# A change to a kernel

A Trainium2 kernel in raw Bass. Each change is traced through the code before it is run; then its result is given, and at the end why.

## The inputs

From the reference program:

~~~python
D_MODEL = 1024
BATCH = 1
SEQ = 256
DEPTH = 1
CTX_LEN = 256
GRID_W = 64
D_MIX = D_MODEL
RW_WIDTH = D_MIX // 2
RW_HEAD = 64
RW_HEADS = RW_WIDTH // RW_HEAD
DECAY_LORA = 64
AAA_LORA = 64
MLA_WIDTH = D_MIX - RW_WIDTH
MLA_HEADS = 8
QK_NOPE = 64
QK_ROPE = 32
QK_DIM = QK_NOPE + QK_ROPE
V_HEAD = MLA_WIDTH // MLA_HEADS
Q_LORA = 384
KV_LORA = 256
AXIS_DIM = QK_ROPE // 2
ROPE_THETA = 10000.0
Q_BLOCK = 128
NORM_EPS = 1e-6
LNX_EPS = 64e-5
ATTN_SCALE = QK_DIM ** -0.5
N_SHIFT = 3 * RW_WIDTH + 2 * DECAY_LORA + 2 * AAA_LORA
MLA_LAT = Q_LORA + KV_LORA + QK_ROPE
D_IN = N_SHIFT + RW_WIDTH + MLA_LAT + MLA_WIDTH
SPLITS = (N_SHIFT, N_SHIFT + RW_WIDTH, N_SHIFT + RW_WIDTH + MLA_LAT)
DEPTH_2 = 2
CHUNK = 64
N_META = 16
N_HEADS = 8
N_KV_HEADS = 2
HEAD_DIM = 128
KV_GROUP = N_HEADS // N_KV_HEADS
ATTN_WIDTH = N_HEADS * HEAD_DIM
IDX_HEADS = 8
IDX_DIM = 64
TOPK_MAX = 256
Q_BLOCK_2 = 64
RNN_WIDTH = D_MODEL
RNN_BLOCKS = 8
RNN_BLOCK_DIM = RNN_WIDTH // RNN_BLOCKS
def setup_inputs(seed=0):
    out = dict(first_inputs(seed))
    for name, value in second_inputs(seed + 1).items():
        if name != "x":
            out[name + "_2"] = value
    return out
def setup_inputs(seed=0):
    import zlib
    import numpy as np
    out = dict(_drawn_inputs(seed))
    spreads = {}
    factors = {'rw_w2': 7.85,
     'rw_a0': 3.393,
     'rw_kk': 3.256,
     'rw_ka': 3.158,
     'rw_lnx_g': 2.97,
     'rw_lnx_b': 4.525,
     'mla_q_norm_g': 8.0,
     'mla_kv_norm_g': 5.397,
     'mix_norm_g_2': 2.793,
     'q_norm_g_2': 8.0,
     'k_norm_g_2': 8.0,
     'rnn_ba_2': 8.0,
     'rnn_bx_2': 8.0,
     'conv_dw_b_2': 4.258,
     'conv_ln_g_2': 6.856,
     'conv_ln_b_2': 6.216,
     'ffn_norm_g_2': 4.344}
    for name, (base, spread) in spreads.items():
        noise = np.random.default_rng([zlib.crc32(name.encode()), seed]).standard_normal(out[name].shape)
        drawn = base * np.exp(spread * noise) if base else spread * noise
        out[name] = jnp.asarray(drawn.astype(out[name].dtype))
    for name, factor in factors.items():
        out[name] = (out[name] * factor).astype(out[name].dtype)
    return out
~~~

## The kernel

This version passes the check below. Parts that the changes do not touch are left out, as marked.

~~~python
from contextlib import ExitStack
import numpy as np
import concourse.bass as bass
from concourse import mybir
F32 = mybir.dt.float32
ALU = mybir.AluOpType
ACT = mybir.ActivationFunctionType
AX_X = mybir.AxisListType.X
P = 128
D = 1024
KD = D // P
TX = 256
T1 = 2 * TX
META = 16
T2 = TX + META
EPS = 1e-6
LNX_EPS = 64e-5
CH = 64
NCH = T1 // CH
MLA_SCALE = 96 ** -0.5
DECAY = float(np.exp(-0.5))
ATT_SCALE = P ** -0.5
IDX_SCALE = 512 ** -0.5
TOPK = 64
BIG = 1e30
TAKEN = -3e38
LAYERS = 2
FT = 22
# ... lines 29 to 36 stand in the diff
    0, 2, 3, 11, 15, 16, 17, 21, 25, 26, 38, 42, 46, 50, 54, 76, 87)
LSTREAM = [*range(3), *range(13, 21), *range(3, 13), *range(22, 26), 21, *range(26, 87)]
QI_M, KI_M, CV_M, Q_M, K_M, V_M, XR_M, YG_M, GA_M, GT_M, END_M = (
    0, 4, 5, 21, 29, 31, 33, 41, 49, 65, 89)
QT = [(0, META), (META, P), (META + P, P)]
KT = [(0, P), (P, P), (2 * P, T2 - 2 * P)]
KEYS = [META, META + P, T2]
SEEN = [(0, META), (META + 64, META + P), (META + 192, T2)]
def key_tiles(t):
    return [(at, min(n, KEYS[t] - at)) for at, n in KT if at < KEYS[t]]
CONST0 = [("ident", 128), ("ones", 128)]
CONST1 = [("blk", 128), ("perm32", 32), ("mcos", TX), ("msin", TX), ("mask", 256),
          ("lev", 384), ("restart", T1)]
CONST2 = [("perm128", 128), ("perm64", 128), ("cosa", T2), ("sina", T2), ("cosi", T2), ("sini", T2),
          ("adm", 3 * T2)]
PARAM1 = [("norm_g", 8), ("ada_b", 24), ("c", 16), ("mu", 28), ("w0", 8), ("a0", 8), ("kk", 4), ("ka", 4),
# ... lines 53 to 66 left out
def along(ap, n):
    return ap.unsqueeze(2).broadcast_to((ap.shape[0], ap.shape[1], n))
def build(nc, x_h, const0_h, const1_h, const2_h, param1_h, param2_h, meta_h, w1_h, w2_h, out_h):
    with ExitStack() as ctx:
        def sb(name, shape):
            return ctx.enter_context(nc.sbuf_tensor(name, shape, F32))
        def sem(name):
            return ctx.enter_context(nc.semaphore(name))
        PS = ctx.enter_context(nc.psum_tensor("PS", [P, 8, 512], F32))
        ring = sb("ring", [P, RING, SLOT])
# ... lines 77 to 81 left out
        smalls = sb("smalls", [P, 256])
# ... lines 83 to 89 left out
        def cut(base, *shape):
            n = int(np.prod(shape))
            assert base + n <= ARENA, (base, n)
            return shaped(arena[:, base:base + n], *shape)
        def small(base, *shape):
            n = int(np.prod(shape))
            assert base + n <= 256, (base, n)
            return shaped(smalls[:, base:base + n], *shape)
# ... lines 98 to 100 left out
        ident, ones = const(c0, CONST0, "ident"), const(c0, CONST0, "ones")
# ... lines 102 to 109 left out
        norm_g, ada_b = const(par, PARAM1, "norm_g"), const(par, PARAM1, "ada_b")
        c_in, mu = const(par, PARAM1, "c"), const(par, PARAM1, "mu", 2, 14)
        w0, a0 = const(par, PARAM1, "w0", 2, 4), const(par, PARAM1, "a0", 2, 4)
        kk_g, ka, rk = const(par, PARAM1, "kk"), const(par, PARAM1, "ka"), const(par, PARAM1, "rk")
        lnx_g, lnx_b = const(par, PARAM1, "lnx_g"), const(par, PARAM1, "lnx_b")
        mq_g, mkv_g, final_g = (const(par, PARAM1, n) for n in ("q_g", "kv_g", "final_g"))
        XT = cut(0, KD, T1)
        KK = XT[:, :, 0:TX]
        REST = cut(4096, 11, TX)
        KVL = cut(6912, 3, T1)
        HT = cut(24832, KD, T1)
        ROWS = cut(33024, 24 * P)
        SQ1 = cut(12544, KD, T1)
        RS1 = cut(8448, T1)
        SH = cut(8448, 14, T1)
        BON = cut(8448 + 12 * T1, 4, TX)
# ... lines 126 to 131 stand in the diff
        DT, GATES = cut(33024, 2, 4, 512), (cut(37120, 4, T1), cut(28928, 4, T1))
        WDIAG = cut(28928, 2, 4, P)
        TA, TB = (cut(33024 + i * 2048, 4, T1) for i in range(2))
        QM, KM, VM = cut(24832, 8, TX), cut(26880, 8, T1), cut(30976, 4, 512)
        PTM, PM, MT1 = cut(37120, 2, 4, TX), cut(10496, 4, 512), cut(10496, 3, 512)
        LSQ, LSK = cut(28928, 3, TX), cut(29696, 2, T1)
        lent = ring[:, :, :].rearrange("p a b -> p (a b)")
        def lend(i, *shape):
            return shaped(lent[:, 512 * i:512 * i + int(np.prod(shape))], *shape)
        VU = lend(0, NCH, 4, 2, CH)
        XL = [lend(at, 2, 4, CH) for at in range(8, 12)] + [cut(38144, 2, 4, CH)]
        ZW = lend(12, 2, 2, 2, 4, CH)
        AS, RH, P1 = cut(11520, 2, 4, CH), cut(12032, 2, 4, CH), cut(38656, 2, 2 * CH)
        BKN = cut(24832, 2, 2, 4, 128)
        MKA, MRB, MRK = cut(26880, 2, 2, 4, CH), cut(27904, 2, 2, 4, CH), cut(28928, 2, 2, 4, CH)
        ST, SP = cut(29952, 2, 2, 4, CH), cut(7424, 2, 4, CH)
# ... lines 148 to 154 stand in the diff
        adm = const(cst, CONST2, "adm", 3, T2)
        q2 = [{n: const(par2[:, l, :], PARAM2, n) for n, _ in PARAM2} for l in range(LAYERS)]
        conv_w = [const(par2[:, l, :], PARAM2, "conv_w", KD, 4) for l in range(LAYERS)]
        dw_w = [const(par2[:, l, :], PARAM2, "dw_w", KD, 31) for l in range(LAYERS)]
        NT = cut(0, KD, T2)
        AT = cut(0, KD, T2)
        QIb = cut(2176, 4, T2)
        KIb = cut(3264, T2)
        Qb = cut(3536, KD, T2)
        Kb = cut(5712, 2, T2)
        Vb = cut(6256, 3, 256)
        XR = cut(7024, KD, T2 + 3)
        YG = cut(9224, KD, T2)
        CVA = cut(11400, KD, T2 + 30)
        CVG = cut(13816, KD, T2)
        GT = cut(15992, 24, T2)
# ... lines 171 to 179 left out
        GH = U4
        DEC = cut(7024, KD, T2)
        RSF, MIX, COSR, SINR, SQS, SQF = (RS2[:, i, :] for i in range(1, 7))
        MG = RG
        MTB = IG
        SG = cut(22520, 2, T2)
        KSW = SG[:, 0, :]
        WI, M8 = small(0, 2, 8), small(16, 8)
        WT, VR = TQ[64:72, 3, :], SB[:, 0:2, :]
        NM, SM, RSM = small(24, 4), small(28, 4), small(32, 4)
        CF, NCF, L1, L2, L3, L4 = (small(40 + 8 * i, 8) for i in range(6))
        EPSB = small(96, 1)
        CSQ = cut(11400, KD, T2)
        CSUM = TQ[:, 1:3, :]
        consts_in, consts1_in, params_in, x_in = (
            sem("consts_in"), sem("consts1_in"), sem("params_in"), sem("x_in"))
# ... lines 196 to 204 stand in the diff
        mq_made, mq_kept, mk_made, mk_kept, mv_made, mv_kept = (
            sem("mq_made"), sem("mq_kept"), sem("mk_made"), sem("mk_kept"), sem("mv_made"), sem("mv_kept"))
        swap_made, roped = sem("swap_made"), sem("roped")
        ms_made, ms_max, ms_exp, mp_ready, mpt_made, mpt_kept, mo_made, mo_kept = (
            sem("ms_made"), sem("ms_max"), sem("ms_exp"), sem("mp_ready"), sem("mpt_made"),
            sem("mpt_kept"), sem("mo_made"), sem("mo_kept"))
        shifted, tanh_ready, bias_ready, lora_made, lora_kept = (
            sem("shifted"), sem("tanh_ready"), sem("bias_ready"), sem("lora_made"), sem("lora_kept"))
        dir_ready, gates_scaled = sem("dir_ready"), sem("gates_scaled")
        kk_sq, kk_sums, kk_var, kk_root = sem("kk_sq"), sem("kk_sums"), sem("kk_var"), sem("kk_root")
        pool_keys = sem("pool_keys")
        keys_ready, bon_in, bon_sums = sem("keys_ready"), sem("bon_in"), sem("bon_sums")
        steps_over, vt_made, vt_kept = sem("steps_over"), sem("vt_made"), sem("vt_kept")
        zeroed = [sem(f"zeroed{i}") for i in range(66)]
        SCAN_COUNTS = dict(
            a_made=NCH, a_kept=NCH, first_masked=NCH, first_ready=NCH, b_made=NCH, b_kept=NCH, t_made=NCH, t_kept=NCH, xl_ready=5 * NCH, z_ready=4 * NCH,
# ... lines 221 to 225 left out
        pn_in, pn_mean, pn_sq, pn_var, pn_root, rw_ready = (
            sem("pn_in"), sem("pn_mean"), sem("pn_sq"), sem("pn_var"), sem("pn_root"), sem("rw_ready"))
        x1_made, x1_kept = sem("x1_made"), sem("x1_kept")
        fn_sq, fn_sums, fn_root = sem("fn_sq"), sem("fn_sums"), sem("fn_root")
        def weights(n, *shape):
            return shaped(ring[:, n % RING, 0:int(np.prod(shape))], *shape)
        def slot_wait(pe, n):
            pe.wait_ge(slot_in[n % RING], 16 * (n // RING + 1))
        def halves(h):
            return slice(64 * h, 64 * h + 64)
# ... lines 236 to 242 left out
        for i in range(14):
            WIN_TILES.append((P, T1, USH[:, i % 4, :], ACT.Copy))
        for i in range(4):
            WIN_TILES.append((P, TX, REST[:, i, :], ACT.Silu))
        for i in range(3):
            WIN_TILES.append((P, TX, REST[:, 4 + i, :], ACT.Copy))
        for i in range(2):
            WIN_TILES.append((P, T1, KVL[:, i, :], ACT.Copy))
        WIN_TILES.append((32, T1, KVL[64:96, 2, :], ACT.Copy))
        for i in range(4):
            WIN_TILES.append((P, TX, REST[:, 7 + i, :], ACT.Silu))
        def keep_mla(act, j):
# ... lines 255 to 258 left out
            nc.scalar.activation(PTM[:, h % 2, :, P * t:P * t + P],
                                 PS[:, 6 + j % 2, :].rearrange("p (s q) -> p s q", s=4),
                                 ACT.Copy).then_inc(mpt_kept, 1)
# ... lines 262 to 279 left out
        consts2_in, params2_in, fm_ready, fn_added, mix_in, h_made = (
            sem("consts2_in"), sem("params2_in"), sem("fm_ready"), sem("fn_added"), sem("mix_in"), sem("h_made"))
        out_in = sem("out_in")
# ... lines 283 to 286 left out
            prob=6, pt_made=6, pt_kept=6, o_made=8, o_kept=8, conv_sum_in=1, conv_sum=1, conv_cent=1, conv_sq=1, conv_sq_in=1,
            conv_sq_sum=1, conv_root=1, conv_normed=1, conv_out=1, br_made=32, br_kept=32, merged=1, gate_made=FT,
            gate_kept=FT, up_made=FT, up_kept=FT, down_used=FT // 2, down_made=KD, h_added=KD)
        L = dict(zip(LAYER_COUNTS, zeroed))
        BASE = [{name: l * n + (SPENT[i] if i < len(SPENT) else 0) for i, (name, n) in enumerate(LAYER_COUNTS.items())}
                for l in range(LAYERS)]
        def slot_of(l, n):
            return R1 + l * N2 + n
        def lslot(l, n, *shape):
            return shaped(ring[:, slot_of(l, n) % RING, :], *shape)
        def lslot_wait(pe, l, n):
            pe.wait_ge(slot_in[slot_of(l, n) % RING], 16 * (slot_of(l, n) // RING + 1))
        def first_token(l):
            return META if l == LAYERS - 1 else 0
        def rounds(l):
            return [(t, g) for t in range(3) for g in range(2) if t or l < LAYERS - 1]
# ... lines 303 to 310 stand in the diff
                sp.wait_ge(x1_made, 2 * (n - WO1) + 2)
            else:
                l, i = divmod(n - R1, N2)
                B = BASE[l]
                for first, last, tile in ((QI_S, KW_S, QI_M), (CV_S, GA_S, CV_M), (GT_S, OR_S, GT_M)):
                    if first <= i < last:
                        sp.wait_ge(L["made"], B["made"] + tile + 2 * (i - first) + 2)
                for one, tile in ((KW_S, CV_M), (GA_S, GT_M)):
                    if i == one:
                        sp.wait_ge(L["made"], B["made"] + tile)
                if OR_S <= i < FF_S:
                    sp.wait_ge(L["br_made"], B["br_made"] + 2 * (i - OR_S) + 2)
                elif FF_S <= i < DN_S:
                    sp.wait_ge(L["up_made"], B["up_made"] + 2 * ((i - FF_S) // 2) + 2)
                elif i >= DN_S:
                    sp.wait_ge(L["down_used"], B["down_used"] + i - DN_S + 1)
        def sync_layers(sp):
            for n in range(R1, R1 + LAYERS * N2):
                slot_free(sp, n - RING)
                sp.dma_start(ring[:, n % RING, :], w2_h[(n - R1) // N2, LSTREAM[(n - R1) % N2]]).then_inc(slot_in[n % RING], 16)
            for f in range(0, KD, 2):
                sp.wait_ge(L["h_added"], BASE[LAYERS - 1]["h_added"] + f + 2)
                sp.dma_start(out_h[:, f:f + 2, :], H[:, f:f + 2, META:T2]).then_inc(out_in, 16)
            sp.wait_ge(out_in, 16 * KD // 2)
        def tensor_layers(pe, l):
            mm = nc.tensor.matmul
            B, NW = BASE[l], slice(0, T2)
            NQ = slice(first_token(l), T2)
            def sum_parts(src, bank, nw, done):
                mm(PS[:, bank, nw], ones, src[:, nw], start=True, stop=True).then_inc(done, 1)
            def norm_sums(nth, bank, nw):
                pe.wait_ge(L["added"], B["added"] + nth + 1)
                sum_parts(SQS, bank, nw, L["sums"])
# ... lines 344 to 355 left out
            for m in range(4):
# ... lines 357 to 364 left out
                if m == 0 and l == 0:
                    pe.wait_ge(fn_added, 1)
                    sum_parts(SQF, 4, slice(META, T2), fn_sums)
# ... lines 368 to 376 left out
            for i in range(8):
                if i == 1:
                    pe.wait_ge(L["kept"], B["kept"] + KI_M + 1)
                    for t in range(2):
                        last = nc.tensor.transpose(PS[:, 4, 8 * t:8 * t + 8], WT[:, META + P * t:META + P * t + P],
                                                   ident[64:72, 64:72])
                    last.then_inc(L["wi_made"], 1)
                if 2 <= i < 6:
                    t, g = divmod(i - 2, 2)
                    nk = slice(0, KEYS[t + 1])
# ... lines 387 to 403 left out
            for i in range(4):
                if i == 3:
                    pe.wait_ge(L["qk_read"], B["qk_read"] + 3)
                    pe.wait_ge(L["kept"], B["kept"] + V_M + 2)
                    for t, (at, n) in enumerate(KT):
                        for g in range(2):
                            last = nc.tensor.transpose(PS[0:n, 4 + t, P * g:P * g + P], VR[:, g, at:at + n], ident)
# ... lines 411 to 433 left out
            for r, (t, g) in enumerate(R):
# ... lines 435 to 443 left out
                for j in range(4):
                    for s, (at, n) in enumerate(key_tiles(t)):
                        last = nc.tensor.transpose(PS[0:n, 4 + j, P * s:P * s + rows], SB[0:rows, j, at:at + n],
                                                   ident[0:rows, 0:rows])
# ... lines 448 to 451 left out
            for g in range(2):
                if g:
                    pe.wait_ge(L["o_kept"], B["o_kept"] + 4)
                for j in range(4):
                    for s, (first, _) in enumerate(SEEN):
                        seen = slice(max(first, first_token(l)), T2)
# ... lines 458 to 526 left out
        def scalar_layers(act, l):
            a = nc.scalar.activation
            B, NW, q2l = BASE[l], slice(0, T2), q2[l]
            Q0 = first_token(l)
            NQ = slice(Q0, T2)
# ... lines 532 to 556 left out
            for i in range(4):
                keep(QI_M + i, QIb[:, i, NQ], ACT.Copy)
            def swap_halves(out, src, n):
                for lo in range(0, src.shape[0], 2 * n):
                    a(out[lo:lo + n], src[lo + n:lo + 2 * n], ACT.Copy, scale=-1.0)
                    last = a(out[lo + n:lo + 2 * n], src[lo:lo + n], ACT.Copy)
                return last
            act.wait_ge(L["made"], B["made"] + KI_M + 1)
            a(WT, PS[64:72, KI_M % 4, NW], ACT.Copy)
            for h in range(2):
                last = a(KIb[halves(h), :], PS[0:64, KI_M % 4, NW], ACT.Copy)
# ... lines 568 to 571 left out
            for i in range(8):
                if i == 1:
                    act.wait_ge(L["wi_made"], B["wi_made"] + 1)
                    a(WI.rearrange("p t h -> p (t h)"), PS[:, 4, 0:16], ACT.Copy).then_inc(L["wi_kept"], 1)
                if 2 <= i < 6:
                    nk = slice(0, KEYS[(i - 2) // 2 + 1])
# ... lines 578 to 581 left out
                for f in range(2):
                    m = CV_M + 2 * i + f
                    c = 2 * (i // 2) + f
                    if i % 2 == 0:
                        keep(m, CVA[:, c, 30:], ACT.Copy, nw=NW)
                    else:
                        keep(m, CVG[:, c, :], ACT.Sigmoid, nw=NW)
            for i in range(8):
                keep(Q_M + i, Qb[:, i, NQ], ACT.Copy)
            for i in range(2):
                keep(K_M + i, Kb[:, i, :], ACT.Copy, nw=NW)
# ... lines 593 to 596 left out
            for i in range(2):
                keep(V_M + i, VR[:, i, :], ACT.Copy, nw=NW)
            for i in range(8):
                if i == 7:
                    for t, (_, rows) in enumerate(KT):
                        act.wait_ge(L["v_turned"], B["v_turned"] + t + 1)
                        a(Vb[0:rows, t, :], PS[0:rows, 4 + t, 0:256], ACT.Copy).then_inc(L["v_kept"], 1)
                keep(XR_M + i, XR[:, i, 3:], ACT.Copy, nw=NW)
# ... lines 605 to 634 left out
            for r, (t, g) in enumerate(R):
# ... lines 636 to 647 left out
                for j in range(4):
                    h = 4 * g + j
                    whole = sum(n == P for _, n in key_tiles(t))
                    if whole:
                        last = a(PT[:, 0:whole, h, first:first + rows],
                                 PS[:, 4 + j, 0:P * whole].rearrange("p (s q) -> p s q", q=P), ACT.Copy)
                    for s, (_, n) in enumerate(key_tiles(t)):
                        if n < P:
                            last = a(PT[0:n, s, h, first:first + rows], PS[0:n, 4 + j, P * s:P * s + rows], ACT.Copy)
# ... lines 657 to 666 left out
            for h in range(8):
                act.wait_ge(L["o_made"], B["o_made"] + h + 1)
                a(AT[:, h, NQ], PS[:, 4 + h % 4, NQ], ACT.Copy).then_inc(L["o_kept"], 1)
# ... lines 670 to 698 left out
        def vector_layers(dve, l):
# ... lines 700 to 702 left out
            B, NW, q2l = BASE[l], slice(0, T2), q2[l]
            Q0 = first_token(l)
            NQ = slice(Q0, T2)
# ... lines 706 to 788 left out
            for i in range(4):
                t, g = divmod(i, 2)
                nk = slice(0, KEYS[t + 1])
# ... lines 792 to 858 left out
            for r, (t, g) in enumerate(R):
# ... lines 860 to 874 left out
                tt(s, s, along(RSM[0:rows], nk), ALU.mult).then_inc(L["prob"], 1)
                conv_work(min(at + 2, to), to)
                if len(R) == 6:
                    if r == 1:
                        rnn_inputs()
                    elif r in (2, 3):
                        rnn_scan(4 * (r - 2), 4 * (r - 1))
                elif r == 0:
                    rnn_inputs()
                elif r in (1, 2):
# ... lines 885 to 887 left out
        def vector_branches(dve, l):
# ... lines 889 to 892 left out
            NQ = slice(first_token(l), T2)
            for i in range(32):
# ... lines 895 to 909 left out
                elif b < 3:
# ... lines 911 to 939 left out
        def heads(c):
            return slice(CH * c, CH * c + CH)
        def scan_values(pe):
            for n in range(NCH):
                for c in range(4):
                    for h in range(2):
                        last = nc.tensor.matmul(PS[halves(1 - h), 4 + n // 2, 256 * (n % 2) + CH * c:256 * (n % 2) + CH * c + CH],
                                                SH[halves(h), 8 + c, CH * n:CH * n + CH], ident[halves(h), halves(h)],
# ... lines 948 to 959 left out
        def chunk_exps(act, n, d, bank):
            S = SCAN[d]
            act.wait_ge(S["sums_made"], n + 1)
            sums = PS[:, bank, :].rearrange("p (c s t) -> p c s t", c=4, s=2)
            nc.scalar.activation(PC[:, d, :, chunk_at(d, n)], sums[:, :, 1, CH - 1 if d == 0 else 0], ACT.Exp, scale=-DECAY)
            nc.scalar.activation(AR[n % 3][:, d].rearrange("p c s t -> p (c s t)"), PS[:, bank, :], ACT.Exp, scale=-DECAY)
# ... lines 966 to 976 left out
        def tensor_scan(pe):
            mm = nc.tensor.matmul
            each = [(q, h) for q in range(4) for h in range(2)]
            def first_products(n, d):
# ... lines 981 to 985 left out
                elif n:
# ... lines 987 to 1003 left out
            def turn(n, d):
# ... lines 1005 to 1010 left out
                for q in range(4):
                    last = nc.tensor.transpose(PS[:, 4 * d + 2, P * q:P * q + P],
                                               BKF[:, d, q, c, :, :].rearrange("p s t -> p (s t)"), ident)
# ... lines 1014 to 1162 left out
        def scalar_scan(act):
            a = nc.scalar.activation
            def q4(bank):
                return bank.rearrange("p (q x) -> p q x", q=4)
            def keep_first(n, d):
# ... lines 1168 to 1171 left out
                a(AS[:, d], q4(PS[:, 4 * d + 2, 0:256]), ACT.Copy).then_inc(S["a_kept"], 1)
            def keep_product(n, l, d):
                S = SCAN[d]
                act.wait_ge(S["p_made"], 5 * n + l)
                a(P1[:, d], PS[:, 4 * d, 0:128], ACT.Copy).then_inc(S["p_kept"], 1)
            def keep_right_side(m, d):
                S = SCAN[d]
                act.wait_ge(S["rh_made"] if m else S["v_made"], m if m else 1)
                a(RH[:, d], q4(PS[:, 4 * d + 3, 0:256]), ACT.Copy).then_inc(S["rh_kept"], 1)
            def keep_solved(m, d):
                S = SCAN[d]
                act.wait_ge(S["u_made"], m + 1)
                for h in range(2):
                    last = a(VU[halves(h), chunk_at(d, m), :, h, :], q4(PS[halves(h), 4 * d + 2, 0:256]), ACT.Copy)
                last.then_inc(S["u_kept"], 1)
            def keep_turned(n, d):
# ... lines 1188 to 1191 left out
                a(BKN[:, n % 2, d], q4(PS[:, 4 * d + 2, :]), ACT.Copy).then_inc(S["t_kept"], 1)
            for d in range(2):
                keep_first(0, d)
            for n in range(NCH + 1):
                m = n - 1
                for l in range(1, 6):
# ... lines 1198 to 1216 left out
                    if l == 5 and m >= 4:
                        for d in range(2):
                            S, c = SCAN[d], chunk_at(d, m)
                            act.wait_ge(S["y_made"], m - 3)
                            a(YF[:, d, :, heads(c - 4)], q4(PS[:, 4 * d + 1, 256:512]), ACT.Copy).then_inc(S["y_kept"], 1)
        def pool_scan(pool):
# ... lines 1223 to 1230 left out
            for n in range(NCH):
                m = n - 1
                for l in range(1, 6):
# ... lines 1234 to 1240 left out
                    if l == 2 and 1 <= m < NCH - 1:
                        for d in range(2):
                            S, c = SCAN[d], chunk_at(d, m)
                            pool.wait_ge(S["s_kept"], m)
                            tt(SP[:, d], ST[:, m % 2, d], along(PC[:, d, :, c], CH), ALU.mult).then_inc(S["sp_ready"], 1)
# ... lines 1246 to 1248 left out
        def vector_scan(dve):
            v = nc.vector
            tt, dr = v.tensor_tensor, v.drain
            def q4(bank):
                return bank.rearrange("p (q x) -> p q x", q=4)
            def part(bank, n, s):
                return q4(bank[:, 0:512 if n >= 4 else 256])[:, :, CH * s:CH * s + CH]
# ... lines 1256 to 1339 left out
                        first_turned(n + 1, l - 3)
                    if l == 5 and n < NCH - 1:
                        for d in range(2):
                            key_products(n + 1, d)
        block = ctx.enter_context(nc.Block())
        @block.sync
        def _(sp):
            sp.dma_start(par[:, 0:total(PARAM1)], param1_h).then_inc(params_in, 16)
            sp.dma_start(c0[:, :], const0_h).then_inc(consts_in, 16)
            for n in range(R1):
                if n >= RING:
                    slot_free(sp, n - RING)
                if n == WO1:
                    sp.wait_ge(steps_over, 4)
                sp.dma_start(ring[:, n % RING, :], w1_h[STREAM[n]]).then_inc(slot_in[n % RING], 16)
                if n == WIN + 1:
# ... lines 1356 to 1362 stand in the diff
                        sp.dma_start(par2[:, l, :], param2_h[l]).then_inc(params2_in, 16)
            sp.wait_ge(pn_var, 1)
            sp.dma_start(cst[:, 0:total(CONST2)], const2_h).then_inc(consts2_in, 16)
            sync_layers(sp)
        @block.tensor
        def _(pe):
            mm = nc.tensor.matmul
            pe.wait_ge(consts_in, 16)
            def decay_products(d):
                for t in range(4):
                    mm(PS[:, 4 + t, :], SH[halves(d), 12, P * t:P * t + P], low[halves(d), 0:512],
                       start=True, stop=False)
                    last = mm(PS[:, 4 + t, :], ones, WDIAG[:, d].rearrange("p c i -> p (c i)"),
                              start=False, stop=True)
                last.then_inc(lora_made, 1)
            def gate_products(d):
                for c in range(4):
# ... lines 1380 to 1408 stand in the diff
                    pe.wait_ge(tanh_ready, 1)
                    pe.wait_ge(bias_ready, 1)
                    decay_products(0)
                if i == 4:
                    pe.wait_ge(lora_kept, 1)
                    decay_products(1)
                if i == 6:
                    pe.wait_ge(lora_kept, 2)
                    pe.wait_ge(shifted, 2)
                    gate_products(0)
                if i == 8:
                    pe.wait_ge(lora_kept, 3)
                    gate_products(1)
                if i == 10:
                    pe.wait_ge(consts1_in, 16)
# ... lines 1424 to 1433 left out
                    for k in range(2):
                        last = mm(PS[:, 5, :], ones, LSK[:, k, :], start=k == 0, stop=k == 1)
                    last.then_inc(lat_sums, 1)
                    last = mm(PS[64:96, 6, 0:TX], perm32[64:96, :], KVL[64:96, 2, TX:T1], start=True, stop=True)
                    last.then_inc(swap_made, 1)
                slot_wait(pe, n)
                for f in range(2):
                    rows, width, dst, _ = WIN_TILES[m - WIN]
                    pe.wait_ge(tile_kept, m - 3)
                    lo = T1 - width
                    out = PS[:, m % 4, 0:width] if rows == P else PS[64:96, m % 4, 0:width]
                    for k in range(KD):
                        if m == WIN:
                            pe.wait_ge(h_ready, k + 1)
                        last = mm(out, weights(n, KD, 256)[:, k, P * f:P * f + rows], HT[:, k, lo:T1],
# ... lines 1449 to 1454 stand in the diff
            slot_wait(pe, UQ + 1)
            for h in range(8):
                if h >= 4:
                    pe.wait_ge(mq_kept, h - 3)
                for k in range(3):
                    w = weights(UQ + h // 4, 3, 384)
                    last = mm(PS[0:96, h % 4, 0:TX], w[:, k, 96 * (h % 4):96 * (h % 4) + 96], REST[:, 4 + k, :],
# ... lines 1462 to 1467 stand in the diff
            last.then_inc(swap_made, 1)
            slot_wait(pe, UKV)
            w = weights(UKV, 2, 1024)
            for h in range(0, 8, 2):
                if h >= 4:
                    pe.wait_ge(mk_kept, h - 2)
                for k in range(2):
                    for j in range(2):
                        last = mm(PS[halves(j), (h + j) % 4, :], w[:, k, 128 * (h + j):128 * (h + j) + 64], KVL[:, k, :],
                                  start=k == 0, stop=k == 1)
                        if k == 1:
                            last.then_inc(mk_made, 1)
            wv = w.rearrange("p k (h t n) -> p k h t n", h=8, t=2)
            for t in range(4):
                pe.wait_ge(mk_kept, t + 5)
# ... lines 1483 to 1490 left out
            for i in range(19):
                if i < 16:
# ... lines 1493 to 1495 left out
                    elif i >= 2:
# ... lines 1497 to 1499 left out
                if i >= 3:
# ... lines 1501 to 1504 left out
                    for s in range(4):
                        last = nc.tensor.transpose(PS[:, 6 + j % 2, P * s:P * s + P],
                                                   PM[:, j % 4, P * s:P * s + P], ident)
# ... lines 1508 to 1527 left out
            def wo_part(i, ks):
                for k in ks:
                    rhs = REST[:, k, :] if k < 4 else REST[:, 7 + k - 4, :]
                    last = mm(PS[:, i % 4, 0:TX], weights(WO1 + i // 2, KD, 256)[:, k, P * (i % 2):P * (i % 2) + P],
                              rhs, start=k == 4, stop=k == 3)
                return last
            for i in range(4):
                if i % 2 == 0:
                    slot_wait(pe, WO1 + i // 2)
                wo_part(i, range(4, 8))
            pe.wait_ge(rw_ready, 1)
            for i in range(8):
                if i >= 4:
                    if i % 2 == 0:
                        slot_wait(pe, WO1 + i // 2)
                    pe.wait_ge(x1_kept, i - 3)
                    wo_part(i, range(4, 8))
                wo_part(i, range(4)).then_inc(x1_made, 1)
            for l in range(LAYERS):
                tensor_layers(pe, l)
        @block.scalar
        def _(act):
            a = nc.scalar.activation
            def inverse_root(out, sums, n, e, done):
                a(out, sums, ACT.Ln, bias=EPSN[:, e:e + 1], scale=1.0 / n)
                nc.scalar.drain()
                last = a(out, out, ACT.Exp, scale=-0.5)
                if done is not None:
# ... lines 1556 to 1568 stand in the diff
                act.wait_ge(lora_made, d + 1)
                for t in range(4):
                    last = a(DT[:, d, t, :], PS[:, 4 + t, :], ACT.Sigmoid)
                last.then_inc(lora_kept, 1)
            def keep_gates(d):
                act.wait_ge(lora_made, d + 3)
                for c in range(4):
                    last = a(GATES[d][:, c, :], PS[:, 4 + c, :], ACT.Sigmoid, bias=a0[:, d, c:c + 1])
                last.then_inc(lora_kept, 1)
            def scale_gates(d):
                act.wait_ge(pool_keys, d + 1)
                for c in range(4):
                    last = a(GATES[d][:, c, :], GATES[d][:, c, :], ACT.Identity, bias=KA1[:, c:c + 1], scale=ka[:, c:c + 1])
                last.then_inc(gates_scaled, 1)
            for i, (rows, width, dst, func) in enumerate(WIN_TILES):
                m = WIN + i
                act.wait_ge(tile_made, m + 1)
# ... lines 1586 to 1588 left out
                a(dst, src, func).then_inc(tile_kept, 1)
# ... lines 1590 to 1598 left out
                if i == 7:
                    keep_gates(1)
                if i == 10:
                    act.wait_ge(kk_var, 1)
                    a(KSS, KSS, ACT.Ln)
                    nc.scalar.drain()
                    a(KSS, KSS, ACT.Exp, scale=-0.5).then_inc(kk_root, 1)
                if i in (13, 15):
                    scale_gates((i - 13) // 2)
                if i == 23:
                    act.wait_ge(keys_ready, 2)
                    nc.scalar.drain()
                    a(LSQ, REST[:, 4:7, :], ACT.Square)
                    a(LSK, KVL[:, 0:2, :], ACT.Square).then_inc(lat_sq, 1)
                if i == 25:
                    act.wait_ge(lat_sums, 1)
# ... lines 1615 to 1620 stand in the diff
            for h in range(8):
                act.wait_ge(mk_made, h + 1)
                a(KM[0:64, h, :], PS[halves(h % 2), h % 4, :], ACT.Copy).then_inc(mk_kept, 1)
            for t in range(4):
                act.wait_ge(mv_made, t + 1)
                a(VM[:, t, :], PS[:, t, :], ACT.Copy).then_inc(mv_kept, 1)
            for i in range(NCH // 2):
                act.wait_ge(vt_made, i + 1)
                for h in range(2):
                    o = halves(1 - h)
                    last = a(VU[o, 2 * i:2 * i + 2, :, h, :].rearrange("p n c i -> p (n c) i"),
                             PS[o, 4 + i, :].rearrange("p (m i) -> p m i", i=CH), ACT.Copy)
                last.then_inc(vt_kept, 1)
            for d in range(2):
                chunk_exps(act, 0, d, d)
            for i in range(18):
# ... lines 1637 to 1658 left out
        def _(pool):
# ... lines 1660 to 1665 left out
            g.tensor_tensor(eye, ident[:, 0:CH], ident[:, CH:P], ALU.add)
# ... lines 1667 to 1680 left out
                g.tensor_tensor(KDS[o].rearrange("p c (n t) -> p c n t", t=CH), BKF[o, 0, :, 4:8, 1 - h, :],
                                BKF[o, 1, :, 4:8, 1 - h, :], ALU.add)
            g.drain()
            g.tensor_tensor(KDS, KDS, SH[:, 0:4, TX:T1], ALU.mult)
            g.drain()
            g.tensor_tensor(KDS, KDS, along(rk, TX), ALU.mult)
            g.drain().then_inc(bon_in, 1)
            pool_scan(pool)
            pool.drain().then_inc(steps_over, 1)
        @block.vector
        def _(dve):
            v = nc.vector
            tt, ts, stt = v.tensor_tensor, v.tensor_scalar, v.scalar_tensor_tensor
            dr = v.drain
            v.memset(EPSN[:, 0:1], EPS)
            v.memset(EPSN[:, 1:2], LNX_EPS)
# ... lines 1697 to 1704 stand in the diff
            last.then_inc(bias_ready, 1)
            rs = RS1
# ... lines 1707 to 1713 stand in the diff
            tt(G1, G1, along(norm_g, 2), ALU.mult)
            dr()
            for k in range(KD):
                for c, lo in ((1, 0), (0, TX)):
                    last = ts(HT[:, k, lo:lo + TX], SQ1[:, k, lo:lo + TX], G1[:, k, c:c + 1], MOD[:, k, c:c + 1],
                              ALU.mult, ALU.add)
                dve.drain().then_inc(h_ready, 1)
            tt(C0, mu[:, 0, :], mu[:, 1, :], ALU.add)
            dr()
            ts(C0, C0, -1.0, 1.0, ALU.mult, ALU.add)
            ts(KA1, ka, -1.0, 1.0, ALU.mult, ALU.add)
            dr()
            for j, i in enumerate(SHIFT_ORDER):
                dve.wait_ge(tile_kept, WIN + j + 1)
                u = USH[:, j % 4, :]
                ts(SH[:, i, :], u, C0[:, i:i + 1], None, ALU.mult)
                for e in range(2):
                    dr()
                    to = SH[:, i, :].rearrange("p (b t) -> p b t", b=2)[:, :, 1 - e:TX - e]
                    of = u.rearrange("p (b t) -> p b t", b=2)[:, :, e:TX - 1 + e]
                    last = stt(to, of, mu[:, e, i:i + 1], to, ALU.mult, ALU.add)
                last.then_inc(shifted, 1)
                if j == 5:
                    dr()
                    for c in range(4):
                        ts(KSC[:, c, :], SH[:, 4 + c, :], kk_g[:, c:c + 1], None, ALU.mult)
                    dr()
                    tt(KSS, KSC, KSC, ALU.mult).then_inc(kk_sq, 1)
                if j == 10:
                    dve.wait_ge(kk_sums, 1)
                    ts(KSS, PS[:, 4:8, :], 1e-24, None, ALU.max).then_inc(kk_var, 1)
# ... lines 1745 to 1750 stand in the diff
                    o = halves(h)
                    last = tt(slots_of(BKF[o, d], 1 - h), by_chunk(GATES[d][o]), by_chunk(SH[o, 4:8, :]), ALU.mult)
                last.then_inc(keys_ready, 1)
            r = slice(64, 96)
            dve.wait_ge(swap_made, 1)
            tt(MT1[r, 2, 0:TX], PS[r, 6, 0:TX], msin[r], ALU.mult)
            tt(KVL[r, 2, TX:T1], KVL[r, 2, TX:T1], mcos[r], ALU.mult)
            dr()
            tt(KVL[r, 2, TX:T1], KVL[r, 2, TX:T1], MT1[r, 2, 0:TX], ALU.add)
            dve.wait_ge(lat_root, 1)
            for k in range(3):
                stt(REST[:, 4 + k, :], REST[:, 4 + k, :], mq_g[:, k:k + 1], MT1[:, 0, 0:TX], ALU.mult, ALU.mult)
            for k in range(2):
# ... lines 1764 to 1769 stand in the diff
            for i in range(4):
                q, part = QM[r, 2 * i:2 * i + 2, :], MT1[r, i % 2, :].rearrange("p (h t) -> p h t", h=2)
                tt(part, PS[r, 4 + i, :].rearrange("p (h t) -> p h t", h=2), over(msin[r], 2), ALU.mult)
                tt(q, q, over(mcos[r], 2), ALU.mult)
                dr()
                last = tt(q, q, part, ALU.add)
            last.then_inc(roped, 1)
            for i in range(17):
                if i < 16:
                    dve.wait_ge(ms_made, i + 1)
                    v.reduce_max(MNEG[:, i:i + 1], PS[:, 2 + i % 4, :], AX_X)
                    dr()
                    ts(MNEG[:, i:i + 1], MNEG[:, i:i + 1], -MLA_SCALE, None, ALU.mult).then_inc(ms_max, 1)
                if i >= 1:
                    j = i - 1
                    dve.wait_ge(ms_exp, j + 1)
# ... lines 1786 to 1821 left out
            tt(GH[:, :, 0:META], H[:, :, 0:META], along(q2[0]["mix_g"], META), ALU.mult).then_inc(fm_ready, 1)
            for i in range(8):
                dve.wait_ge(x1_made, i + 1)
                stt(XT[:, i, TX:T1], PS[:, i % 4, 0:TX], MOD[:, 16 + i, 0:1], XT[:, i, TX:T1],
# ... lines 1826 to 1828 left out
def layout_constants():
# ... lines 1830 to 1838 left out
    t = {"ident": np.eye(P), "ones": np.ones((P, P))}
# ... lines 1840 to 1874 left out
def layout_first(v):
    par = {"norm_g": columns(v["norm_g"]), "ada_b": columns(v["ada_b"]),
# ... lines 1877 to 1935 left out
~~~

## The check

Each version is built for the chip and then run in the instruction-level simulator with its race detector on. The run must end, and the outputs must be finite and agree with the reference within bounds. A version can fail by a data race, a semaphore race, a deadlock, NaN or inf, wrong values, a read of memory that it has not written, or a refusal by the build. The simulator fills memory that was never written with NaN and refuses most reads of bytes that still belong to an earlier tile. The race detector takes semaphore waits and drains, with what follows from them, as order. Queue order serves between TensorE's matmuls and transposes, except in the row-tile case below; on another engine it does not order a compute instruction's write after an earlier compute instruction's read, whatever the distance. It also counts as data races, when nothing orders them, two engines on one PSUM bank and 32-partition quadrant, reads included; two matmuls from different row tiles of one tiling mode into one bank and quadrant; and two Pool instructions in which different Q7 cores both read or both write the same 16 partitions, the cores being counted from each operand's start partition. A wait on an engine's compute instruction covers its earlier compute instructions. Most reads of SBUF or PSUM bytes last written under another tensor's name are refused, padding included.

## Change 1, to the kernel above

~~~diff
--- before.py
+++ after.py
@@ -29,8 +29,8 @@
 RING = 4
 SLOT = 2048
 ARENA = 39168
-ADA, WIN, UQ, UKV, WO1, R1 = 0, 12, 26, 28, 29, 33
-STREAM = [*range(12), 18, 14, 15, 12, 13, 16, 17, *range(19, 26), *range(27, 34)]
+ADA, WIN, GATE, UQ, UKV, WO1, R1 = 0, 8, 22, 26, 28, 29, 33
+STREAM = [*range(8), 18, 14, 15, 12, 13, 16, 17, *range(19, 26), *range(8, 12), *range(27, 34)]
 LORA, N1 = 26, 34
 SHIFT_ORDER = (12, 13, 4, 5, 6, 7, 0, 1, 2, 3, 8, 9, 10, 11)
 (QI_S, KW_S, CV_S, Q_S, K_S, V_S, XR_S, YG_S, GA_S, GT_S, OR_S, OA_S, OC_S, WO_S, FF_S, DN_S, N2) = (
@@ -126,6 +126,7 @@
         KDS = cut(15616, 4, TX)
         BKF = cut(16640, 2, 4, NCH, 2, CH)
         low = cut(23808, 1024)
+        SCW, ROWSG = cut(32768, KD, 32), cut(30976, KD * P)
         KSS, KSC = cut(16640, 4, T1), cut(18688, 4, T1)
         YF = cut(30976, 2, 4, TX)
         USH = cut(30976, 4, T1)
@@ -148,7 +149,7 @@
         AR, EX = [cut(at, 2, 4, 2, CH) for at in (14592, 37120, 10496)], cut(7936, 2, 4, CH)
         SC, MOD, G1 = small(0, KD, 2), small(16, 24, 2), small(64, KD, 2)
         C0, KA1, PC = small(80, 14), small(96, 4), small(100, 2, 4, NCH)
-        EPSN = small(252, 2)
+        EPSN, SEL = small(252, 2), small(176, 2)
         FM = small(168, KD)
         MNEG, MSUM, MRS = small(204, 16), small(220, 16), small(236, 16)
         cosa, sina, cosi, sini = (const(cst, CONST2, n) for n in ("cosa", "sina", "cosi", "sini"))
@@ -196,9 +197,10 @@
         slot_in = [sem(f"slot_in{i}") for i in range(RING)]
         tile_made, tile_kept = sem("tile_made"), sem("tile_kept")
         lora_in = sem("lora_in")
-        c_sig, c_silu = sem("c_sig"), sem("c_silu")
+        c_sig = sem("c_sig")
         sq_ready, sums_ready, root_ready, mod_made = (
             sem("sq_ready"), sem("sums_ready"), sem("root_ready"), sem("mod_made"))
+        c_spread, gate_rows, gate_added = sem("c_spread"), sem("gate_rows"), sem("gate_added")
         h_ready = sem("h_ready")
         lat_sq, lat_sums, lat_root, lat_normed = (
             sem("lat_sq"), sem("lat_sums"), sem("lat_root"), sem("lat_normed"))
@@ -303,8 +305,10 @@
         def slot_free(sp, n):
             if n < WIN:
                 sp.wait_ge(tile_made, n + 1)
+            elif n < GATE:
+                sp.wait_ge(tile_made, WIN + 2 * (n - WIN) + 2)
             elif n < UQ:
-                sp.wait_ge(tile_made, WIN + 2 * (n - WIN) + 2)
+                sp.wait_ge(tile_made, n + 15)
             elif n < WO1:
                 sp.wait_ge(mv_made, 4)
             elif n < R1:
@@ -1356,7 +1360,7 @@
                     sp.dma_start(low, w1_h[LORA, :, 0:1024]).then_inc(lora_in, 16)
                 if n == 1:
                     sp.dma_start(XT, x_h).then_inc(x_in, 16)
-                if n == RING - 1:
+                if n == WIN + 1:
                     sp.dma_start(cst[:, 0:total(CONST1)], const1_h).then_inc(consts1_in, 16)
                     sp.dma_start(H[:, :, 0:META], meta_h).then_inc(consts2_in, 16)
                     for l in range(LAYERS):
@@ -1380,29 +1384,30 @@
                     last = mm(PS[:, 4 + c, :], low[halves(d), 512 + P * c:512 + P * c + P],
                               SH[halves(d), 13, :], start=True, stop=True)
                 last.then_inc(lora_made, 1)
-            pe.wait_ge(c_silu, 1)
+            def mod_rows(n, bank):
+                for k in range(KD):
+                    o = slice(32 * (k % 4), 32 * (k % 4) + 32)
+                    last = mm(PS[o, bank, 0:256], SCW[:, k, :], weights(n, KD, 256)[:, k, :], start=k < 4, stop=k >= 4)
+                last.then_inc(tile_made, 1)
+            pe.wait_ge(c_spread, 1)
             for n in range(ADA, WIN + 1):
                 if n < WIN:
                     slot_wait(pe, n)
                     if n >= 4:
                         pe.wait_ge(tile_kept, n - 3)
-                    for k in range(KD):
-                        last = mm(PS[0:2, n % 4, 0:256], SC[:, k, :], weights(n, KD, 256)[:, k, :],
-                                  start=k == 0, stop=k == KD - 1)
-                    last.then_inc(tile_made, 1)
+                    mod_rows(n, n % 4)
                 if n >= 1:
                     pe.wait_ge(tile_kept, n)
                     for m in (2 * n - 2, 2 * n - 1):
-                        last = nc.tensor.transpose(PS[:, 5, 2 * m:2 * m + 2], ROWS[0:2, P * m:P * m + P],
-                                                   ident[0:2, 0:2])
-                if n == 5:
+                        last = mm(PS[:, 5, 2 * m:2 * m + 2], ROWS[:, P * m:P * m + P], SEL, start=True, stop=True)
+                if n == 3:
                     pe.wait_ge(sq_ready, 1)
                     for k in range(KD):
                         mm_k = mm(PS[:, 4, :], ones, SQ1[:, k, :], start=k == 0, stop=k == KD - 1)
                     mm_k.then_inc(sums_ready, 1)
             last.then_inc(mod_made, 1)
             m = WIN
-            for n in range(WIN, UQ):
+            for n in range(WIN, GATE):
                 i = m - WIN
                 if i == 2:
                     pe.wait_ge(lora_in, 16)
@@ -1449,6 +1454,17 @@
                                   start=k == 0, stop=k == KD - 1)
                     last.then_inc(tile_made, 1)
                     m += 1
+            pe.wait_ge(c_spread, 2)
+            for n in range(GATE, UQ):
+                slot_wait(pe, n)
+                pe.wait_ge(tile_kept, m - 3)
+                mod_rows(n, m % 4)
+                m += 1
+            for i in range(KD):
+                if i % 2 == 0:
+                    pe.wait_ge(tile_kept, m - 3 + i // 2)
+                last = mm(PS[:, 7, 2 * i:2 * i + 2], ROWSG[:, P * i:P * i + P], SEL, start=True, stop=True)
+            last.then_inc(gate_rows, 1)
             pe.wait_ge(lat_normed, 1)
             pe.wait_ge(tile_kept, m)
             slot_wait(pe, UQ)
@@ -1462,6 +1478,7 @@
                               start=k == 0, stop=k == 2)
                 last.then_inc(mq_made, 1)
             pe.wait_ge(mq_kept, 8)
+            pe.wait_ge(gate_added, 1)
             for i in range(4):
                 last = mm(PS[64:96, 4 + i, :], perm32[64:96, :],
                           QM[64:96, 2 * i:2 * i + 2, :].rearrange("p h t -> p (h t)"), start=True, stop=True)
@@ -1556,13 +1573,13 @@
                     last.then_inc(done, 1)
             act.wait_ge(params_in, 16)
             a(SC[:, :, :], c_in.rearrange("p (k c) -> p k c", c=2), ACT.Sigmoid).then_inc(c_sig, 1)
-            for n in range(12):
+            for n in range(ADA, WIN):
                 act.wait_ge(tile_made, n + 1)
-                a(ROWS[0:2, 256 * n:256 * n + 256], PS[0:2, n % 4, 0:256], ACT.Copy).then_inc(tile_kept, 1)
-                if n == 3:
+                a(ROWS[:, 256 * n:256 * n + 256], PS[:, n % 4, 0:256], ACT.Copy).then_inc(tile_kept, 1)
+                if n == 1:
                     act.wait_ge(x_in, 16)
                     a(SQ1, XT, ACT.Square).then_inc(sq_ready, 1)
-                if n == 5:
+                if n == 3:
                     act.wait_ge(sums_ready, 1)
                     inverse_root(RS1, PS[:, 4, :], D, 0, root_ready)
             def keep_decays(d):
@@ -1615,6 +1632,10 @@
                     a(MT1[:, 0, 0:TX], PS[:, 4, 0:TX], ACT.Ln, bias=EPSN[:, 0:1], scale=1.0 / 384)
                     inverse_root(MT1[:, 1, :], PS[:, 5, :], 256, 0, None)
                     a(MT1[:, 0, 0:TX], MT1[:, 0, 0:TX], ACT.Exp, scale=-0.5).then_inc(lat_root, 1)
+            for i in range(4):
+                m = WIN + 28 + i
+                act.wait_ge(tile_made, m + 1)
+                a(ROWSG[:, 256 * i:256 * i + 256], PS[:, m % 4, 0:256], ACT.Copy).then_inc(tile_kept, 1)
             for h in range(8):
                 act.wait_ge(mq_made, h + 1)
                 a(QM[0:96, h, :], PS[0:96, h % 4, 0:TX], ACT.Copy).then_inc(mq_kept, 1)
@@ -1697,8 +1718,15 @@
             dr()
             dve.wait_ge(params_in, 16)
             dve.wait_ge(c_sig, 1)
-            tt(SC, SC, c_in.rearrange("p (k c) -> p k c", c=2), ALU.mult).then_inc(c_silu, 1)
+            tt(SC, SC, c_in.rearrange("p (k c) -> p k c", c=2), ALU.mult)
+            v.memset(SCW, 0.0)
+            dr()
+            v.tensor_copy(SCW[:, :, 0:2], SC).then_inc(c_spread, 1)
             dve.wait_ge(consts_in, 16)
+            tt(SEL, ident[:, 0:2], ident[:, 32:34], ALU.add)
+            for j in (2, 3):
+                dr()
+                tt(SEL, SEL, ident[:, 32 * j:32 * j + 2], ALU.add)
             for d in range(2):
                 for c in range(4):
                     last = ts(WDIAG[:, d, c, :], ident, w0[:, d, c:c + 1], None, ALU.mult)
@@ -1707,7 +1735,7 @@
             dve.wait_ge(root_ready, 1)
             tt(SQ1, XT, over(rs, KD), ALU.mult)
             dve.wait_ge(mod_made, 1)
-            tt(MOD, PS[:, 5, 0:48].rearrange("p (m c) -> p m c", c=2), along(ada_b, 2), ALU.add)
+            tt(MOD[:, 0:16, :], PS[:, 5, 0:32].rearrange("p (m c) -> p m c", c=2), along(ada_b[:, 0:16], 2), ALU.add)
             dr()
             ts(G1, MOD[:, 8:16, :], 1.0, None, ALU.add)
             dr()
@@ -1745,6 +1773,10 @@
                 if j == 11:
                     dve.wait_ge(kk_root, 1)
                     tt(KK, two(KSC), two(KSS), ALU.mult).then_inc(dir_ready, 1)
+            dr()
+            v.memset(SCW, 0.0)
+            dr()
+            v.tensor_copy(SCW[:, :, 0:2], SC).then_inc(c_spread, 1)
             for d in range(2):
                 dve.wait_ge(gates_scaled, d + 1)
                 for h in range(2):
@@ -1764,6 +1796,9 @@
                 last = stt(KVL[:, k, :], KVL[:, k, :], mkv_g[:, k:k + 1], MT1[:, 1, :], ALU.mult, ALU.mult)
             last.then_inc(lat_normed, 1)
             dr()
+            dve.wait_ge(gate_rows, 1)
+            tt(MOD[:, 16:24, :], PS[:, 7, 0:16].rearrange("p (m c) -> p m c", c=2), along(ada_b[:, 16:24], 2), ALU.add
+               ).then_inc(gate_added, 1)
             dve.wait_ge(mq_made, 1)
             v.tensor_copy(KM[r, :, :], over(KVL[r, 2, :], 8))
             dve.wait_ge(swap_made, 2)
~~~

### Trace

1. Hunks in order.
- Constants: WIN 12→8, new GATE=22, `STREAM` reordered.
- `SCW` at arena 32768..33024, `ROWSG` at 30976..32000.
- `SEL` at smalls 176..178.
- Semaphore `c_silu` dropped; `c_spread`, `gate_rows`, `gate_added` added.
- `slot_free` gains a branch for weights 22..25.
- The CONST1, meta and param2 DMAs move from n=3 to n=9.
- PE: `mod_rows` writes four quadrants of bank n%4; `SEL` matmuls into bank 5 replace transposes; the sums move to n=3.
- PE: a gate phase after the WIN tiles writes banks m%4 and bank 7, then a wait on `gate_added`.
- ACT: eight keeps of 128 partitions, the square after n=1, the root after n=3; four late keeps into `ROWSG`.
- DVE: `SCW` and `SEL` built; MOD added in two parts; `SCW` rebuilt after the shift loop.

2. Is the stream aligned? Entries 0..7 are ada, 8..14 are `18, 14, 15, 12, 13, 16, 17`, 15..21 are 19..25, 22..25 are 8..11, and 26..32 are 27..33. That makes 33 = R1, with UQ=26, UKV=28 and WO1=29 unmoved. WIN_TILES has 14+4+3+2+1+4 = 28 tiles, two per weight 8..21, so m ends at 36. The numbering agrees.

3. Do the slot releases match? Weight 7 waits for tile_made 8. Weight 8 waits for 8+0+2 = 10, and weight 21 for 8+26+2 = 36. Weight 22 waits for `n + 15` = 37, weight 25 for 40, and the gate phase makes tiles 37..40. Each release follows the last matmul that reads its slot.

4. Is `mod_rows` correct arithmetic? For k=0 and k=4, `o` is 0:32; for k=3 and k=7 it is 96:128. `start=k < 4` opens each quadrant once and k+4 adds to it. The Trainium skill's PSUM page gives the zero region as bank × written quadrants, so the start at k=1 does not clear quadrant 0. All operands span 128 contraction rows, so one row tile is used. `SCW` is [128, 32] per k, with columns 2..31 zeroed by `v.memset(SCW, 0.0)`, so all 128 output rows are written and finite. The sum over the four quadrants is the full product.

5. Does `SEL` perform that sum? `ident[:, 0:2]` plus columns 32:34, 64:66 and 96:98 gives SEL[p, c] = 1 where p%32 = c. The lhsT `ROWS[:, P*m:P*m+P]` is 128×128, so the output is [128, 2]. Starting every pair in bank 5 clears bits only; earlier pairs keep their data. PE n=1 makes m=0,1 and n=8 makes m=14,15, filling columns 0..31, which the MOD add reads. Values are right once `SEL` is complete.

6. Who orders those writes before the first read? The DVE stream is:
`v.tensor_copy(SCW[:, :, 0:2], SC).then_inc(c_spread, 1)`
`dve.wait_ge(consts_in, 16)`
`tt(SEL, ident[:, 0:2], ident[:, 32:34], ALU.add)`
and then two rounds of `dr()` and `tt(SEL, SEL, ...)`. None of the three adds increments a semaphore. The next DVE increment printed is `last.then_inc(bias_ready, 1)`, after the `WDIAG` work.

7. The PE side by hand: wait consts_in 16, wait `c_spread` 1, n=0 slot wait and eight matmuls, tile_made 1. At n=1: slot wait, `mod_rows(1, 1)`, wait tile_kept 1, then `mm(PS[:, 5, 0:2], ROWS[:, 0:128], SEL, ...)`. The `c_spread` wait covers DVE instructions up to the tensor_copy only, and the `SEL` adds stand after it.

8. Could another path carry the order? tile_kept comes from ACT, whose keep of n=0 waits for tile_made 1, params_in and its own queue; ACT has taken no DVE semaphore there. slot_in comes from DMAs of weights 0 and 1, issued by SP without a DVE wait. consts_in is a DMA completion, which both engines wait on and which orders neither after the other. PE first waits on `bias_ready` in the WIN loop, past all of n=1..8. At n=3 `sq_ready` is ACT's, fed by x_in. The PE lines of this loop are all in the hunk. Nothing orders the `SEL` writes before the reads at n=1.

9. Would the bytes be unwritten in practice? PE still has to receive 1 MiB for weight 0 and another for weight 1, and to round-trip through ACT, while DVE needs only three small adds after consts_in. The values will very likely be in place, so the defect is the missing order rather than an unwritten read.

10. Remaining places: does `SCW` collide with `USH`? `USH[:, 3, :]` covers 32512..33024. ACT first writes it at i=3, after tile_made 12, which follows all PE reads of tiles 1..8. The rebuild follows `dr()` after j=13 on DVE, which waited for all 14 keeps. Ordered both ways.

11. `ROWSG` lies over USH slots 0 and 1, last read by DVE at j=12 and 13. ACT's first write needs tile_made 37, PE needs `c_spread` 2, and DVE signals that after the drained loop. `VM` overlays the same bytes later, behind mv_made, so PE's reads come first.

12. Gate phase: m=36..39 waits for tile_kept 33..36. The bank 7 matmuls at i=0,2,4,6 wait for 37,38,39,40, matching 256-column pieces. DVE's earlier read of `PS[:, 4:8, :]` at j=10 precedes `c_spread` 2. DVE reads bank 7 after gate_rows, and PE waits `gate_added` before rewriting bank 7. DVE's `gate_rows` wait follows `lat_normed`; PE produces gate_rows before waiting for `lat_normed`, so no cycle forms.

13. The late CONST1 DMA at n=9 needs tile_made 6, which does not depend on consts1_in in any printed line; PE first waits for it at i=10. Pool's opening lines are left out. `low` (23808..24832) at n=9 lies clear of SQ1 and HT.

14. Weighing: numbering, values, overlays and counts hold. The one fault is `SEL`, written by DVE after the increment that releases PE and read by PE with no wait between. The race detector goes by waits, so it should meet this at the first `SEL` matmul. The forecast is a data race on the SBUF bytes of `SEL`.

Verdict before the run: it fails with a data race (chance of passing: 5 in 100).

### Result

The version failed with a data race.

~~~text
RaceCondition: Single-core race (core 0)
READ(smalls) without proper synchronization with prior op WRITE(smalls) which is DVE instruction #8, but this READ is only synchronized with DVE instructions through #5.
Prior Instruction I-9956 : DVE TensorTensor out=[dt.float32@smalls_set+176:[[256, 128], [1, 2]]] in=[dt.float32@smalls_set+176:[[256, 128], [1, 2]], dt.float32@c0_set+96:[[256, 128], [1, 2]]] op=AluOpType.add 
Current Instruction I-505 :  PE Matmult wait:S[tile_kept]>=1 out=[dt.float32@PS_set+2560:[[4096, 128], [1, 2]]] in=[dt.float32@smalls_set+176:[[256, 128], [1, 2]], dt.float32@arena_set+33024:[[39168, 128], [1, 128]]] start_tensor_calc=True stop_tensor_calc=True tile_size=(128, 128) tile_position=(0, 0) 
~~~

## Trying a fix

Step 8 found this. The read is PE's first `SEL` matmul; DVE instruction #8 is the `c0_set+96` add, and `c_spread` reaches only #5, the `tensor_copy`. The increment must follow all three adds, so the copy carrying it moves below them; the second rebuild leaves `SEL` alone.

~~~diff
--- before.py
+++ after.py
@@ -1722,5 +1722,4 @@
             v.memset(SCW, 0.0)
             dr()
-            v.tensor_copy(SCW[:, :, 0:2], SC).then_inc(c_spread, 1)
             dve.wait_ge(consts_in, 16)
             tt(SEL, ident[:, 0:2], ident[:, 32:34], ALU.add)
@@ -1728,4 +1727,5 @@
                 dr()
                 tt(SEL, SEL, ident[:, 32 * j:32 * j + 2], ALU.add)
+            v.tensor_copy(SCW[:, :, 0:2], SC).then_inc(c_spread, 1)
             for d in range(2):
                 for c in range(4):
~~~

PE's existing wait for `c_spread` 1 then covers the copy and every DVE instruction before it, the three `SEL` adds included. No count or address changes. DVE now waits for `consts_in` before that increment, but PE already waits for the same DMA first, so no cycle arises. The remaining risk is a second fault that stopping at the first `SEL` read hid, in the gate phase or under a left-out line; the printed overlays and bank uses look ordered. Chance of passing: 85 in 100.

The patched version passed the check.

The run confirms that the moved increment orders all three `SEL` adds before PE's reads, and that no second fault stood behind them; the patched version was not run on a chip. The patch cures the fault. It orders slightly more than the fault needs: the first `SCW` copy now stands behind DVE's wait for `consts_in` and the `SEL` adds. PE's n=0 matmuls, which already waited for `consts_in`, now come after those adds too, although PE first reads `SEL` at n=1.

## Why change 1 failed

The rule comes from the check's text and the message: a wait on an engine's compute instruction covers that instruction and the engine's compute instructions before it, not later ones.

Before the change these lines needed no such order. The transposes read `ident[0:2, 0:2]`, which a DMA fills and PE waits for through `consts_in`, and DVE's `SC` product carried `c_silu` itself.

The architecture page of the Trainium skill calls unsynchronised access a real hazard. A chip has no order here either, but sixteen matmuls and an ACT copy stand between, so a stale read looks unlikely; not run.

The trace in hindsight. The verdict before the run was right. Steps 6 to 8 decided it, and they hold: the increment sits on the copy, the adds follow it, and no ACT, DMA or `bias_ready` path orders them before n=1.

Step 9 rested on a timing guess: the weight DMAs may have landed before `c_spread` rises, so they need not hold PE back. Its likely outcome remains not run on a chip.

The patched version keeps the numbering, overlays and gate phase of steps 2 to 5 and 10 to 13, so those doubts are settled for the simulator. Step 13 left Pool's unseen opening lines open, and that pass closes them there too.

To carry over. When a change makes one engine build a new operand for another, check for every operand that the reader uses that some wait before the read, directly or through another engine's waits, covers that operand's last write, as a wait for an increment on that write or on a later compute instruction or drain of the engine that builds it does. The operands need not share one semaphore. If an increment is added to a shared semaphore, recount its later waits.
